# A change to a kernel

A Trainium2 kernel in raw Bass for eight cores. Each change is traced through the code before it is run; then its result is given, and at the end why.

## The inputs

From the reference program:

~~~python
D_MODEL = 1024
BATCH = 32
SEQ = 2048
DEPTH = 1
DEC_BATCH = 32
DEC_SEQ = 16
PAST_LEN = 2048
CHUNK = 64
LRU_WIDTH = D_MODEL // 2
ATTN_WIDTH = D_MODEL - LRU_WIDTH
HEAD_DIM = 64
N_HEADS = ATTN_WIDTH // HEAD_DIM
N_LRU_BLOCKS = 8
LRU_BLOCK = LRU_WIDTH // N_LRU_BLOCKS
CONV_WIDTH = 4
LRU_C = 8.0
LEFT_CHUNKS = 8
BAND = (LEFT_CHUNKS + 1) * CHUNK
MAX_REL = 128
D_FF = ((8 * D_MODEL // 3 + 255) // 256) * 256
IN_COLS = 2 * LRU_WIDTH + 3 * ATTN_WIDTH
EPS = 1e-6
CACHE_ROWS = min(LEFT_CHUNKS * CHUNK, PAST_LEN)
def setup_inputs(seed: int = 0) -> dict:
    key = jax.random.key(seed)
    ks = jax.random.split(key, 24)
    f32 = jnp.float32
    def nrm(k, shape, s):
        return s * jax.random.normal(k, shape, f32)
    u = jax.random.uniform(ks[14], (DEPTH, LRU_WIDTH), f32, 0.9, 0.999)
    s = u ** (1.0 / LRU_C)
    lam = jnp.log(s) - jnp.log1p(-s)
    return {
        'x_prompt': nrm(ks[0], (BATCH, SEQ, D_MODEL), 1.0),
        'x_sample': nrm(ks[1], (DEC_BATCH, DEC_SEQ, D_MODEL), 1.0),
        'state_conv': nrm(ks[2], (DEPTH, DEC_BATCH, CONV_WIDTH - 1, LRU_WIDTH), 1.0),
        'state_lru': nrm(ks[3], (DEPTH, DEC_BATCH, LRU_WIDTH), 0.5),
        'cache_k': nrm(ks[4], (DEPTH, DEC_BATCH, CACHE_ROWS, N_HEADS, HEAD_DIM), 1.0),
        'cache_v': nrm(ks[5], (DEPTH, DEC_BATCH, CACHE_ROWS, N_HEADS, HEAD_DIM), 1.0),
        'norm_mix': 1.0 + nrm(ks[6], (DEPTH, D_MODEL), 0.05),
        'w_in': nrm(ks[7], (DEPTH, D_MODEL, IN_COLS), D_MODEL ** -0.5),
        'conv_w': nrm(ks[8], (DEPTH, CONV_WIDTH, LRU_WIDTH), CONV_WIDTH ** -0.5),
        'conv_b': nrm(ks[9], (DEPTH, LRU_WIDTH), 0.02),
        'lru_wa': nrm(ks[10], (DEPTH, N_LRU_BLOCKS, LRU_BLOCK, LRU_BLOCK), LRU_BLOCK ** -0.5),
        'lru_ba': nrm(ks[11], (DEPTH, LRU_WIDTH), 0.02),
        'lru_wx': nrm(ks[12], (DEPTH, N_LRU_BLOCKS, LRU_BLOCK, LRU_BLOCK), LRU_BLOCK ** -0.5),
        'lru_bx': nrm(ks[13], (DEPTH, LRU_WIDTH), 0.02),
        'lru_lambda': lam,
        'rel_bias': nrm(ks[15], (DEPTH, N_HEADS, 2 * MAX_REL + 1), 0.1),
        'norm_lru_out': 1.0 + nrm(ks[16], (DEPTH, LRU_WIDTH), 0.05),
        'norm_attn_out': 1.0 + nrm(ks[17], (DEPTH, ATTN_WIDTH), 0.05),
        'w_out': nrm(ks[18], (DEPTH, D_MODEL, D_MODEL), D_MODEL ** -0.5),
        'norm_ffn': 1.0 + nrm(ks[19], (DEPTH, D_MODEL), 0.05),
        'w_gate': nrm(ks[20], (DEPTH, D_MODEL, D_FF), D_MODEL ** -0.5),
        'w_up': nrm(ks[21], (DEPTH, D_MODEL, D_FF), D_MODEL ** -0.5),
        'w_down': nrm(ks[22], (DEPTH, D_FF, D_MODEL), D_FF ** -0.5),
        'norm_final': 1.0 + nrm(ks[23], (D_MODEL,), 0.05),
    }
~~~

## The kernel

This version passes the check below. Parts that the changes do not touch are left out, as marked.

~~~python
import numpy as np
from contextlib import ExitStack
import concourse.bass as bass
import concourse.mybir as mybir
from concourse.bass_utils import run_bass_kernel_spmd
F32 = mybir.dt.float32
BF16 = mybir.dt.bfloat16
AF = mybir.ActivationFunctionType
ALU = mybir.AluOpType
D = 1024
LW = 512
DFF = 2816
# ... lines 13 to 28 left out
NSLOTS = 66
NCAST = 14
SS1, R1, SS2, R2, SS3, R3, SSA, SL0, RL, SCA = (0, 4, 8, 12, 16, 20, 24, 28, 32, 36)
# ... lines 32 to 34 left out
def tiles_of(NSEQ, SEQ, NS, DSEQ):
    NT = SEQ // 512
    tiles = []
    for s in range(NSEQ):
        for t in range(NT):
            tiles.append(dict(kind="p", s=s, t=t, nb=4, nr=128, ntok=512, nseg=1, L=512, last=(t == NT - 1),
                              row0=s * SEQ + t * 512, woff=(t % 2) * 512, vblk=[(4 * t + b) % 8 for b in range(4)]))
    tiles.append(dict(kind="s", s=0, t=0, nb=1, nr=NS * DSEQ, ntok=NS * DSEQ, nseg=NS, L=DSEQ, last=True, row0=0,
                      woff=512, vblk=[4]))
    return tiles
def casts_of(late_k):
    gu = [(g, i) for i in range(NF // 2) for g in "gu"]
    order = [("in", i) for i in (0, 2, 1, 3, 4, 5, 6, 7)] + [("v", 0), ("v", 1)] + [("out", i) for i in range(4)]
    ks, dn = [("k", 0), ("k", 1)], [("dn", half, i) for half in range(2) for i in range(6)]
    return order + (gu + dn + ks if late_k else gu[:16] + ks + gu[16:] + dn)
# ... lines 50 to 65 left out
def rounds_of(T, NS):
    us = units_of(T, NS)
    if T["kind"] == "s":
        return [[i, i + 1] for i in range(0, len(us), 2)] + [[]]
    out = []
    for i, (m, hg, kb, fst, lst) in enumerate(us):
        if fst or len(out[-1]) == 3:
            out.append([])
        out[-1].append(i)
    return out + [[]]
def plan_of(T, NS):
    plan = [[] for _ in range(NSLOTS)]
    def put(s, *step):
        plan[s].append(step)
# ... lines 80 to 86 stand in the diff
    for b in range(T["nb"]):
        put(34 + b if prompt else 24, "v", b)
# ... lines 89 to 96 stand in the diff
        for sq in range(NS):
            for half in range(2):
                put(25 + 7 * sq + half, "ckx", sq, half)
                put(26 + 7 * sq + half, "ck", sq, half)
            for i in range(4):
                put((28, 30, 31, 32)[i] + 7 * sq, "att", 4 * sq + i)
            put(29 + 7 * sq, "cv", sq, 0)
            put(30 + 7 * sq, "cv", sq, 1)
        put(54, "att", 4 * NS)
        put(55, "att", 4 * NS + 1)
        put(56, "sqA", 0)
    l = 0 if prompt else 10
    for pr in range(2):
        for q in range(2):
            c = 2 * pr + q
            put(l + (19, 29)[pr] + q, "conv", c)
            put(l + (21, 31)[pr] + q, "ucb", c)
            put(l + (21, 28)[pr] + q, "gelA", c)
            put(l + (23, 30)[pr] + q, "gelB", c)
# ... lines 116 to 122 stand in the diff
        put(18, "state")
    for b in range(T["nb"]):
        s = 39 + 4 * b if prompt else 56
        put(s, "sca", b)
        put(s + 1, "yab", b)
        put(s + 2, "tA", b)
        put(s + 3, "o", b, 0)
        put(s + 4 if prompt else s + 3, "o", b, 1)
# ... lines 131 to 136 stand in the diff
    dt = lambda n, s, k="ExternalInput", d=F32: nc.dram_tensor(n, s, d, kind=k).ap()
    xp = dt("x_prompt", [NSEQ * SEQ, D])
    xs = dt("x_sample", [NS * DSEQ, D])
    state_conv = dt("state_conv", [NS, 3, LW])
# ... lines 141 to 173 left out
    ext = dt("ext", [8, 400], "Internal")
    tiles = tiles_of(NSEQ, SEQ, NS, DSEQ)
    J = len(tiles)
    BLK, UN, GRP, KV, LAST = [0], [0], [0], [0], [0]
    for T in tiles:
# ... lines 179 to 190 left out
    fturn, mturn, mpos, xturn, fn, mn, mlast = {}, {}, {}, {}, [0] * 4, [0] * 3, 0
# ... lines 192 to 201 left out
    xload_at = {}
    for p in range(J + 2):
        for s in range(NSLOTS):
            now += 1
            if p >= 2 and s < tiles[p - 2]["nb"]:
                xturn["n3", p - 2, s] = len(xturn)
            if p < J and 5 <= s < 5 + tiles[p]["nb"]:
                xload_at[p, s - 5] = now
            if 1 <= p <= J:
# ... lines 211 to 215 left out
                else:
                    if ck[2] == 0:
                        for b in range(tiles[j]["nb"]):
                            take_f(("d", j, ck[1], b), b)
                    if ck[2] % 2 == 0:
                        i = ck[2] // 2
                        f_loads.append([(j, "dn", ck[1], i), 10 * j + 5 * ck[1] + i + 1 if i < 5 else
                                        ("d", j, ck[1], tiles[j]["nb"] - 1), now + (1 if i < 5 else 0)])
            for step in mix(p, s):
                nbank = 3 if tiles[p]["kind"] == "p" else 2
                kind, a = step[0], step[1:]
                if kind in ("t1", "t2", "tA", "in", "v", "k", "ssl", "o", "ck"):
# ... lines 228 to 231 left out
                elif kind == "att":
                    for i in rounds[p][a[0]]:
                        take_m(("s", p, i), nbank)
                if kind in ("sq1", "sq2"):
                    xturn["t" + kind[2], p, a[0]] = len(xturn)
                if kind == "ckx":
                    xturn["ck", p, a[0], a[1]] = len(xturn)
                if kind == "in" and a[0] % 2 == 0:
                    m_loads.append([(p, "in", a[0] // 2), ("in", p, a[0] + 1)])
                if kind in ("v", "k") and a[0] == 0:
                    for half in range(2):
                        m_loads.append([(p, kind, half), (kind, p, tiles[p]["nb"] - 1)])
                if kind == "o" and a == (0, 0):
                    for half in range(4):
                        m_loads.append([(p, "out", half), ("o", p, tiles[p]["nb"] - 1, 1)])
    xorder = list(xturn)
    casts = casts_of(SEQ >= 1536)
    cast_no = {key: i for i, key in enumerate(casts)}
    cast_at = cast_slots(len(casts))
    castpos = lambda key: NSLOTS * cast_at[cast_no[key]][0] + cast_at[cast_no[key]][1] + 9
    fslot = {l[0]: i for i, l in enumerate(f_loads)}
    mslot = {l[0]: i for i, l in enumerate(m_loads)}
# ... lines 254 to 260 stand in the diff
        for half in range(2):
            order += [(slot0 + (28 + 7 * (sq - 1) + half if sq else 10), 2, half, ("ck", sq, half)),
                      (slot0 + (31 + 7 * (sq - 1) + half if sq else 10), 3, half, ("cv", sq, half))]
    order = [o[3] for o in sorted(order, key=lambda o: o[:3])]
    with ExitStack() as es:
        sb = lambda n, s, d=F32: es.enter_context(nc.sbuf_tensor(n, s, d))
        sem = lambda n: es.enter_context(nc.semaphore(n))
        fw = sb("fw", [128, NFW, 2048], BF16)
        mw = sb("mw", [128, NMW, 2048], BF16)
        X = sb("X", [128, 2, 4, D])
# ... lines 271 to 284 left out
        xsb = sb("xsb", [128, 2, D], BF16)
# ... lines 286 to 289 left out
        gfin = sb("gfin", [128, D])
        gw = sb("gw", [128, 2, 4, 128], BF16)
        ident = sb("ident", [128, 128], BF16)
# ... lines 293 to 295 left out
        st = sb("st", [128, 96])
# ... lines 297 to 305 left out
        CB = lambda c: cst[:, 16 + c: 17 + c]
        HBA = lambda c: cst[:, 20 + c: 21 + c]
        HBX = lambda c: cst[:, 24 + c: 25 + c]
        C8 = lambda c: cst[:, 28 + c: 29 + c]
        HC8 = lambda c: cst[:, 32 + c: 33 + c]
        EM05 = cst[:, 40:41]
        EP05 = cst[:, 41:42]
        s_x = [sem("x%d" % b) for b in range(4)]
        s_ext, s_bias, s_gfin, g_mask = sem("ext"), sem("bias"), sem("gfin"), sem("g_mask")
        s_cast = [sem("cast%d" % i) for i in range(NCAST)]
        w_in_r = w_in.rearrange("(k p) c -> p k c", p=128)
        w_out_r = w_out.rearrange("(k p) c -> p k c", p=128)
        w_gu_r = {"g": w_gate.rearrange("(k p) c -> p k c", p=128), "u": w_up.rearrange("(k p) c -> p k c", p=128)}
        w_d_r = w_down.rearrange("(k p) c -> p k c", p=128)
        def scratch(key):
            kind, *i = key
# ... lines 322 to 346 left out
        identf, turnf = scr[:, 0, 0:128], scr[:, 0, 128:256]
        rows, cols = scr[0:64, 0, 256:384], scr[0:64, 0, 384:512]
        E8 = scr[0:8, 1, :]
        u_rows, u_misc, u_e8, u_cols, u_cst, u_gains = (sem("u_" + n) for n in ("rows", "misc", "e8", "cols", "cst", "gains"))
        u_clr, u_gst, u_id, u_half, u_lam, u_ext = (sem("u_" + n) for n in ("clr", "gst", "id", "half", "lam", "ext"))
# ... lines 352 to 354 left out
                     (norm_mix, 32), (norm_ffn, 40), (norm_lru_out, 48), (norm_attn_out, 52)]]
        def setup_sync(sp):
            for w, r in vectors[5:]:
                if r == 32:
                    sp.wait_ge(u_clr, 1)
                sp.dma_start(out=rows[r:r + w.shape[0], :], in_=w).then_inc(u_rows, 16)
            for b in range(4):
                sp.dma_start(out=X[:, 0, b, :], in_=xp[b * 128:(b + 1) * 128, :]).then_inc(s_x[b], 16)
            sp.wait_ge(u_ext, 2)
            sp.dma_start(out=ext, in_=E8[:, 0:400]).then_inc(s_ext, 16)
        def setup_gpsimd(g):
            for n in range(4):
                cast(g, n)
            g.memset(gst[:], 0.0).then_inc(u_gst, 1)
            g.memset(scr[:, 0, 0:256], 0.0).then_inc(u_id, 1)
            g.wait_ge(u_id, 1)
            g.affine_select(out=identf[:], in_=identf[:], pattern=[[-1, 128]], compare_op=ALU.not_equal, fill=1.0,
# ... lines 372 to 387 left out
        def setup_vector(v):
# ... lines 389 to 393 left out
            v.tensor_scalar(out=E8[:, 0:257], in0=E8[:, 0:257], scalar1=E8[:, 256:257], scalar2=8.0, op0=ALU.subtract,
                            op1=ALU.mult).then_inc(u_ext, 1)
# ... lines 396 to 398 left out
            for q in range(4):
                ch = slice(32 * q, 32 * q + 32)
                v.tensor_copy(out=gains[ch, :, :].rearrange("p g k -> p (g k)"), in_=cols[32:64, 32 * q:32 * q + 24]
                              ).then_inc(u_gains, 1)
                v.tensor_copy(out=cst[ch, 0:20], in_=cols[0:32, 32 * q:32 * q + 20])
                v.tensor_scalar(out=cst[ch, 20:28], in0=cols[0:32, 32 * q + 20:32 * q + 28], scalar1=0.5, scalar2=None,
                                op0=ALU.mult)
                v.tensor_copy(out=cst[ch, 44:48], in_=cols[0:32, 32 * q + 28:32 * q + 32]).then_inc(u_cst, 1)
            v.wait_ge(u_id, 3)
            v.tensor_copy(out=ident[:], in_=identf[:])
            v.tensor_copy(out=turned[:], in_=turnf[:])
            v.wait_ge(u_lam, 2)
            v.tensor_scalar(out=cst[:, 28:32], in0=cst[:, 44:48], scalar1=-8.0, scalar2=None, op0=ALU.mult)
            v.tensor_scalar(out=cst[:, 32:36], in0=cst[:, 44:48], scalar1=-4.0, scalar2=None, op0=ALU.mult)
        def setup_scalar(a):
            a.dma_start(out=E8[:, 0:257], in_=rel_bias).then_inc(u_e8, 16)
            for w, r in vectors[:5]:
# ... lines 416 to 421 left out
            a.dma_start(out=gfin[:], in_=bass.AP(tensor=norm_final.tensor, offset=0, ap=[[0, 128], [1, D]])
                        ).then_inc(s_gfin, 16)
            a.wait_ge(u_cst, 4)
            a.activation(out=cst[:, 44:48], in_=cst[:, 44:48], func=AF.Exp, scale=-1.0).then_inc(u_lam, 1)
            a.wait_ge(u_lam, 1)
            a.activation(out=cst[:, 44:48], in_=cst[:, 44:48], func=AF.Ln, bias=1.0).then_inc(u_lam, 1)
        block = es.enter_context(nc.Block())
        s_f = [sem("f%d" % i) for i in range(NFW)]
        s_m = [sem("m%d" % i) for i in range(NMW)]
        s_y = [sem("y%d" % b) for b in range(4)]
        s_k, s_v, s_state, s_tail = sem("k"), sem("v"), sem("state"), sem("tail")
        s_ck, s_cv = [sem("ck%d" % h) for h in range(2)], [sem("cv%d" % h) for h in range(2)]
        f_filled = [sem("f_filled%d" % i) for i in range(4)]
        f_taken = [sem("f_taken%d" % i) for i in range(4)]
        m_filled = [sem("m_filled%d" % i) for i in range(3)]
        m_taken = [sem("m_taken%d" % i) for i in range(3)]
        p_pv, p_dn = sem("p_pv"), sem("p_dn")
        a_sq1, a_ucb, a_gsq, a_e1, a_e2, a_tg, a_sqrt, a_sqA, a_sq2, a_tanh, a_sq3, a_cv = (
# ... lines 440 to 448 stand in the diff
        bank = lambda key: mturn[key][0]
        fbank = lambda key: fturn[key][0]
        V = lambda T, c, k: tmp[:, c % 2, k - 1, 0:T["ntok"]]
        yv = lambda c: gbuf[:, c, :].bitcast(BF16)[:, 0:512]
# ... lines 453 to 456 left out
        xpar = (J - 1) % 2
        cstK = lambda half: X[:, xpar, 1 + half, :].rearrange("p (c f) -> p c f", c=2)
        cstV = lambda half: X[:, xpar, 3, :].rearrange("p (c f) -> p c f", c=2) if half == 0 else ya[:, 1:3, :]
# ... lines 460 to 479 left out
        def wait_xsb(e, key):
            i = xturn[key] - 2
            if i >= 0:
                old = xorder[i]
                if old[0] == "n3":
                    e.wait_ge(a_sq3, BLK[old[1]] + old[2] + 1)
                else:
                    wait_filled(e, old)
        @block.tensor
        def _(pe):
            def free(key):
                if mturn[key][1]:
                    pe.wait_ge(m_taken[mturn[key][0]], mturn[key][1])
                return mturn[key][0]
            def f_free(key):
                if fturn[key][1]:
                    pe.wait_ge(f_taken[fturn[key][0]], fturn[key][1])
# ... lines 497 to 501 left out
            def transposes(key, signal, at, nr):
                pe.wait_ge(signal, at)
                t = free(key)
                q = xturn[key] % 2
                for k in range(8):
                    i = pe.transpose(out=bf8(t)[:, k, 0:nr], in_=xsb[0:nr, q, k * 128:(k + 1) * 128],
                                     identity=ident[0:nr, 0:nr])
                i.then_inc(m_filled[t], 1)
            def feed_forward(j, s):
                T = tiles[j]
                nb, nr, TS, ck = T["nb"], T["nr"], slice(0, T["ntok"]), chunk(j, s)
                if ck[0] in "gu":
                    f = ck[1]
                    if s == 0:
                        for b in range(nb):
# ... lines 517 to 544 left out
            def project(p, T, m):
                TS = slice(0, T["ntok"])
                if m == (8 if T["kind"] == "s" else 0):
                    for b in range(T["nb"]):
                        wait_taken(pe, ("t1", p, b))
# ... lines 550 to 567 left out
            def gates(p, T, c):
                TS = slice(0, T["ntok"])
# ... lines 570 to 574 left out
            def squares(p, T, pr):
                nr = T["nr"]
                pe.wait_ge(g_y2, 4 * p + 2 * pr + 2)
# ... lines 578 to 583 left out
            def scores(p, T, u):
                m, hg, kb, _, _ = units[p][u]
                t = free(("s", p, u))
                if T["kind"] == "p":
                    nk, kcol, qs, ncol = 128, ((4 * T["t"] + m - 4 + kb) % 8) * 128, slice(m * 128, (m + 1) * 128), 128
                    kbi = {3: 0, 4: 1}.get(kb)
                    bias = None if kbi is None else biasT[:, kbi, hg * 4:hg * 4 + 4, :]
                elif m < NS:
                    nk, kcol, qs, ncol = 128, kb * 128, slice(m * 16, m * 16 + 16), 16
                    bias = biasT[:, 0, hg * 4:hg * 4 + 4, 0:16] if kb == 3 else None
                else:
                    nk, kcol, qs, ncol = 64, 512, slice(0, 64), 64
                    bias = biasN[:, hg * 4:hg * 4 + 4, :]
# ... lines 597 to 630 left out
            def attention(p, T, i):
                if i == 0:
                    pe.wait_ge(g_mask, 1)
# ... lines 634 to 644 left out
            def y_transposes(p, T, b):
                nr = T["nr"]
                pe.wait_ge(d_yab, BLK[p] + b + 1)
                t = free(("tA", p, b))
                for hp in range(4):
                    i = pe.transpose(out=bf8(t)[:, hp, 0:nr], in_=yab[0:nr, b % 2, hp * 128:(hp + 1) * 128],
                                     identity=ident[0:nr, 0:nr])
                i.then_inc(m_filled[t], 1)
            def out(p, T, b, half):
                nr = T["nr"]
                if b == 0 and half == 0:
                    pe.wait_ge(g_yl, 4 * p + 4)
# ... lines 657 to 668 left out
            for p in range(J + 1):
                for s in range(NSLOTS):
                    if p:
                        feed_forward(p - 1, s)
# ... lines 673 to 679 stand in the diff
                            rows(p, T, kind, a[0])
                        elif kind == "ga":
                            gates(p, T, a[0])
                        elif kind == "ssl":
# ... lines 684 to 686 left out
                        elif kind == "att":
# ... lines 688 to 692 left out
                        elif kind == "t2":
                            transposes(("t2", p, a[0]), d_xs2, BLK[p] + a[0] + 1, T["nr"])
        @block.scalar
        def _(a):
            setup_scalar(a)
            def feed_forward(j, s):
                ck, TS = chunk(j, s), slice(0, tiles[j]["ntok"])
                if ck[0] == "g":
# ... lines 701 to 704 left out
                    a.activation(out=scr[:, f % 2, TS], in_=psF[fbank(("g", j, f))][:, TS], func=AF.Tanh,
                                 scale=0.5).then_inc(a_tanh, 1)
            def square3(j, b):
                nr, q = tiles[j]["nr"], xturn["n3", j, b] % 2
                for half in range(2):
                    wait_ftaken(a, ("d", j, half, b))
                wait_xsb(a, ("n3", j, b))
                a.activation(out=xsb[0:nr, q, :], in_=X[0:nr, j % 2, b, :], func=AF.Square,
                             accum_out=st[0:nr, SS3 + b:SS3 + b + 1]).then_inc(a_sq3, 1)
            def square1(p, T, b):
                nr, q = T["nr"], xturn["t1", p, b] % 2
                a.wait_ge(s_x[b], 16 * (p + 1))
                wait_xsb(a, ("t1", p, b))
                a.activation(out=xsb[0:nr, q, :], in_=X[0:nr, p % 2, b, :], func=AF.Square,
                             accum_out=st[0:nr, SS1 + b:SS1 + b + 1]).then_inc(a_sq1, 1)
            def project(p, T, m):
                TS, c, t = slice(0, T["ntok"]), m % 4, bank(("in", p, m))
                wait_filled(a, ("in", p, m))
                if m < 4:
                    if p:
                        a.wait_ge(g_hist, 4 * (p - 1) + c + 1)
# ... lines 726 to 729 left out
                elif m < 8:
                    if p:
                        wait_filled(a, ("o", p - 1, tiles[p - 1]["nb"] - 1, 1))
# ... lines 733 to 740 left out
            def rows(p, T, which, b):
# ... lines 742 to 748 left out
                if T["last"]:
                    if which == "k" or T["kind"] == "s":
                        a.wait_ge(d_yab, BLK[p])
                    else:
                        a.wait_ge(g_hist, 4 * p + 4)
                    a.activation(out=kvst(T, which, b), in_=psM[t][0:nr, :], func=AF.Copy).then_inc(m_taken[t], 1)
            def conv_copy(p, T, c):
                TS = slice(0, T["ntok"])
# ... lines 757 to 760 left out
            def gelu_square(p, T, c):
                TS = slice(0, T["ntok"])
# ... lines 763 to 766 left out
            def gelu_tanh(p, T, c):
                a.wait_ge(g_g2, 4 * p + c + 1)
                a.activation(out=V(T, c, 1), in_=V(T, c, 1), func=AF.Tanh).then_inc(a_tg, 1)
            def gates(p, T, c):
                TS = slice(0, T["ntok"])
# ... lines 772 to 774 left out
                a.activation(out=V(T, c, 1), in_=psM[tr][:, TS], func=AF.Tanh, bias=HBA(c),
                             scale=0.5).then_inc(m_taken[tr], 1)
                wait_filled(a, ("ga", p, c, 1))
                if 4 * p + c - 1 > 0:
                    a.wait_ge(g_yl, 4 * p + c - 1)
                a.activation(out=V(T, c, 2), in_=psM[ti][:, TS], func=AF.Tanh, bias=HBX(c),
                             scale=0.5).then_inc(m_taken[ti], 1)
                wait_taken(a, ("ga", p, c, 0))
                a.activation(out=V(T, c, 3), in_=V(T, c, 1), func=AF.Exp, bias=HC8(c), scale=HC8(c)).then_inc(a_e1, 1)
                a.wait_ge(a_e1, 4 * p + c + 1)
                a.activation(out=V(T, c, 1), in_=V(T, c, 1), func=AF.Exp, bias=C8(c), scale=C8(c)).then_inc(a_e2, 1)
            def root(p, T, c):
                a.wait_ge(a_e2, 4 * p + c + 1)
                a.activation(out=V(T, c, 1), in_=V(T, c, 1), func=AF.Sqrt, bias=0.25, scale=-0.25).then_inc(a_sqrt, 1)
# ... lines 789 to 801 left out
            def exponentials(p, T, u):
                U, t, m = UN[p] + u, bank(("s", p, u)), units[p][u][0]
                wait_filled(a, ("s", p, u))
                if T["kind"] == "p":
                    if U >= 4:
                        a.wait_ge(p_pv, U - 3)
                    if units[p][u][2]:
                        a.activation(out=pT[:, U % 4, :], in_=psM[t][:], func=AF.Exp, scale=0.125).then_inc(m_taken[t], 1)
                    else:
# ... lines 811 to 813 left out
                        a.activation(out=pv[64:128, :, 64:128], in_=sv[64:128, :, 64:128], func=AF.Exp,
                                     scale=0.125).then_inc(m_taken[t], 1)
                else:
                    sv = psM[t][:].rearrange("p (j q) -> p j q", j=4)
                    pv = pT[:, U % 4, 0:256].rearrange("p (j q) -> p j q", j=4)
                    if m < NS:
                        a.wait_ge(g_z, u + 1)
                        a.activation(out=pv[:, :, m * 16:m * 16 + 16], in_=sv[:, :, 0:16], func=AF.Exp,
                                     scale=0.125).then_inc(m_taken[t], 1)
                    else:
                        a.wait_ge(p_pv, U - 3)
                        a.activation(out=pv[0:64, :, :], in_=sv[0:64, :, 0:64], func=AF.Exp,
                                     scale=0.125).then_inc(m_taken[t], 1)
            def square_y(p, T, b):
                nr = T["nr"]
                a.wait_ge(d_fin, GRP[p] + 2 * b + 2)
                if BLK[p] + b >= 1:
                    a.wait_ge(a_sqA, BLK[p] + b)
                a.activation(out=yab[0:nr, b % 2, :], in_=ya[0:nr, b, :], func=AF.Square,
                             accum_out=st[0:nr, SSA + b:SSA + b + 1]).then_inc(a_sqA, 1)
            def square2(p, T, b):
# ... lines 835 to 838 left out
                a.activation(out=xsb[0:nr, q, :], in_=X[0:nr, p % 2, b, :], func=AF.Square,
                             accum_out=st[0:nr, SS2 + b:SS2 + b + 1]).then_inc(a_sq2, 1)
            for p in range(J + 2):
                for s in range(NSLOTS):
                    if p >= 2 and s < tiles[p - 2]["nb"]:
# ... lines 844 to 876 left out
        def _(v):
            setup_vector(v)
            def feed_forward(j, s):
                T, ck, TS = tiles[j], chunk(j, s), slice(0, tiles[j]["ntok"])
                nb, nr = T["nb"], T["nr"]
                if ck[0] == "u":
# ... lines 883 to 885 left out
                    v.scalar_tensor_tensor(out=s0, in0=s0, scalar=1.0, in1=psF[tg][:, TS], op0=ALU.add,
                                           op1=ALU.mult).then_inc(f_taken[tg], 1)
                    wait_ftaken(v, ("g", j, f))
                    wait_ffilled(v, ("u", j, f))
                    v.scalar_tensor_tensor(out=hT[:, f, TS], in0=s0, scalar=0.5, in1=psF[tu][:, TS], op0=ALU.mult,
                                           op1=ALU.mult).then_inc(f_taken[tu], 1)
# ... lines 892 to 898 left out
            def final(j, b):
                nr = tiles[j]["nr"]
                v.wait_ge(s_gfin, 16)
                v.wait_ge(g_r3, BLK[j] + b + 1)
                v.scalar_tensor_tensor(out=X[0:nr, j % 2, b, :], in0=X[0:nr, j % 2, b, :], scalar=st[0:nr, R3 + b:R3 + b + 1],
                                       in1=gfin[0:nr, :], op0=ALU.mult, op1=ALU.mult).then_inc(d_y, 1)
            def scale(key, rcol, ready, at, done, par, nr, b):
                v.wait_ge(ready, at)
                v.tensor_scalar(out=xsb[0:nr, xturn[key] % 2, :], in0=X[0:nr, par, b, :],
                                scalar1=st[0:nr, rcol + b:rcol + b + 1], scalar2=None, op0=ALU.mult).then_inc(done, 1)
            def gained(key, dst, gain, nr, b):
# ... lines 910 to 912 left out
                v.tensor_tensor(out=dst[:, :, b * 128:b * 128 + nr], in0=bf8(t)[:, 0:n, 0:nr],
                                in1=gain.unsqueeze(2).to_broadcast([128, n, nr]),
                                op=ALU.mult).then_inc(m_taken[t], 1)
            def conv(p, T, c):
# ... lines 917 to 919 left out
                if T["kind"] == "s":
                    v.wait_ge(g_si, 3 * ((NS + 1) // 2))
                if 4 * p + c - 1 > 0:
                    v.wait_ge(d_yl, 4 * p + c - 1)
                    v.wait_ge(g_hp, 4 * p + c - 1)
# ... lines 925 to 931 left out
            def gelu(p, T, c):
                TS = slice(0, T["ntok"])
                v.wait_ge(a_tg, 4 * p + c + 1)
                v.scalar_tensor_tensor(out=gbuf[:, c, TS], in0=V(T, c, 1), scalar=1.0, in1=gbuf[:, c, TS], op0=ALU.add,
                                       op1=ALU.mult).then_inc(d_gl, 1)
            def gate(p, T, c):
                wait_taken(v, ("ga", p, c, 1))
                v.wait_ge(d_cv, 16 * p + 4 * c + 4)
                v.scalar_tensor_tensor(out=V(T, c, 2), in0=V(T, c, 2), scalar=1.0, in1=V(T, c, 4), op0=ALU.add,
                                       op1=ALU.mult).then_inc(d_iu, 1)
            def scan(p, T, c):
                TS = slice(0, T["ntok"])
# ... lines 944 to 946 left out
                v.tensor_tensor(out=V2, in0=V2, in1=V1, op=ALU.mult).then_inc(d_b, 1)
                v.wait_ge(d_b, 4 * p + c + 1)
                if p:
                    v.wait_ge(g_hp, 4 * (p - 1) + c + 1)
# ... lines 951 to 956 left out
                v.scalar_tensor_tensor(out=V2, in0=gbuf[:, c, TS], scalar=0.5, in1=V4, op0=ALU.mult,
                                       op1=ALU.mult).then_inc(d_yl, 1)
            def tail(p, T):
                v.wait_ge(g_w, GW[p + 1])
# ... lines 961 to 966 left out
            def sum_squares(p, T, pr):
                nb, nr, t = T["nb"], T["nr"], bank(("ssl", p, pr))
                wait_filled(v, ("ssl", p, pr))
                if pr == 0:
                    v.tensor_scalar(out=st[0:nr, SL0:SL0 + nb], in0=psM[t][0:nr, 0:nb], scalar1=1.0 / LW, scalar2=EPS,
                                    op0=ALU.mult, op1=ALU.add).then_inc(m_taken[t], 1)
                else:
                    wait_taken(v, ("ssl", p, 0))
                    v.scalar_tensor_tensor(out=st[0:nr, TLC:TLC + nb], in0=psM[t][0:nr, 0:nb], scalar=1.0 / LW,
                                           in1=st[0:nr, SL0:SL0 + nb], op0=ALU.mult, op1=ALU.add).then_inc(m_taken[t], 1)
            def finish(p, T, u):
# ... lines 978 to 989 left out
                v.tensor_tensor(out=ya[0:nq, b, hg * 256:(hg + 1) * 256].rearrange("p (h d) -> p h d", h=4),
                                in0=ov[:, :, 0:64], in1=r.unsqueeze(2).to_broadcast([nq, 4, 64]),
                                op=ALU.mult).then_inc(d_fin, 1)
            def scale_y(p, T, b):
                nr = T["nr"]
                v.wait_ge(g_sca, BLK[p] + b + 1)
                if b >= 2:
                    wait_filled(v, ("tA", p, b - 2))
                v.tensor_scalar(out=yab[0:nr, b % 2, :], in0=ya[0:nr, b, :], scalar1=st[0:nr, SCA + b:SCA + b + 1],
                                scalar2=None, op0=ALU.mult).then_inc(d_yab, 1)
            def residual(p, T, b, half):
                nr, t = T["nr"], bank(("o", p, b, half))
                xh = X[0:nr, p % 2, b, half * 512:(half + 1) * 512]
                wait_filled(v, ("o", p, b, half))
                v.scalar_tensor_tensor(out=xh, in0=psM[t][0:nr, :], scalar=st[0:nr, RL + b:RL + b + 1], in1=xh,
                                       op0=ALU.mult, op1=ALU.add).then_inc(m_taken[t], 1)
            def cached_keys(p, sq, half):
                q = xturn["ck", p, sq, half] % 2
                v.wait_ge(s_ck[half], 16 * (sq + 1))
                wait_xsb(v, ("ck", p, sq, half))
                v.tensor_copy(out=xsb[:, q, :].rearrange("p (cb f) -> p cb f", cb=2), in_=cstK(half)).then_inc(d_ck, 1)
            for p in range(J + 2):
                for s in range(NSLOTS):
                    if (p, s) == (0, 18):
                        v.wait_ge(u_misc, 16 * 4)
                        v.tensor_copy(out=gw[:], in_=gst[:])
                    if 1 <= p <= J:
                        feed_forward(p - 1, s)
                    if p >= 2 and 1 <= s <= tiles[p - 2]["nb"]:
# ... lines 1019 to 1027 stand in the diff
                        elif kind == "gelB":
                            gelu(p, T, x[0])
                        elif kind == "ga":
                            gate(p, T, x[0])
                        elif kind == "scan":
                            scan(p, T, x[0])
                        elif kind == "ssl":
# ... lines 1035 to 1041 left out
                        elif kind == "att" and x[0]:
# ... lines 1043 to 1050 left out
                        elif kind == "xs2":
                            scale(("t2", p, x[0]), R2, g_r2, BLK[p] + x[0] + 1, d_xs2, p % 2, T["nr"], x[0])
# ... lines 1053 to 1057 left out
        def _(g):
            setup_gpsimd(g)
            def rsqrt(nr, ss, tc, rc, ready, at, mid, done):
                g.wait_ge(ready, at)
                g.tensor_scalar(out=st[0:nr, tc:tc + 1], in0=st[0:nr, ss:ss + 1], scalar1=1.0 / D, scalar2=EPS, op0=ALU.mult,
                                op1=ALU.add).then_inc(mid, 1)
                g.wait_ge(mid, at)
                g.tensor_tensor(out=st[0:nr, rc:rc + 1], in0=st[0:nr, tc:tc + 1], in1=EM05[0:nr, :], op=ALU.pow).then_inc(done, 1)
            def store(j, b):
                T = tiles[j]
                nr, r0 = T["nr"], T["row0"] + b * 128
# ... lines 1069 to 1074 stand in the diff
                    if c == 0 and LAST[p]:
                        g.wait_ge(d_tail, LAST[p])
                    if T["kind"] == "s":
                        g.wait_ge(g_si, 3 * ((NS + 1) // 2))
                    for sg in range(T["nseg"]):
                        g.tensor_copy(out=tails[:, sg // 2, CV(sg):CV(sg) + 12].rearrange("p (j c) -> p j c", c=4)[:, :, c],
                                      in_=uv(T, c)[:, sg, T["L"]:T["L"] + 3]).then_inc(g_w, 1)
                if T["kind"] == "p":
                    g.wait_ge(d_cv, 16 * p + 4 * c + 4)
                    if T["last"]:
                        g.memset(upre[:, c, 0:3], 0.0).then_inc(g_hist, 1)
                    else:
                        g.tensor_copy(out=upre[:, c, 0:3], in_=upre[:, c, 512:515]).then_inc(g_hist, 1)
# ... lines 1088 to 1095 left out
            def gelu_poly(p, T, c):
                V1 = V(T, c, 1)
                g.wait_ge(a_gsq, 4 * p + c + 1)
                g.tensor_scalar(out=V1, in0=V1, scalar1=C1, scalar2=C0, op0=ALU.mult, op1=ALU.add).then_inc(g_g1, 1)
                g.wait_ge(g_g1, 4 * p + c + 1)
                g.tensor_tensor(out=V1, in0=V1, in1=gbuf[:, c, 0:T["ntok"]], op=ALU.mult).then_inc(g_g2, 1)
            def after_scan(p, T, c):
# ... lines 1103 to 1105 left out
                if T["last"]:
                    for sg in range(nseg):
                        g.tensor_copy(out=tails[:, sg // 2, HV(sg) + c:HV(sg) + c + 1],
                                      in_=seg(T, V4)[:, sg, L - 1:L]).then_inc(g_w, 1)
                    g.memset(hprev[:, c, 0:1], 0.0).then_inc(g_hp, 1)
                else:
                    g.tensor_copy(out=hprev[:, c, 0:1], in_=V4[:, T["ntok"] - 1:T["ntok"]]).then_inc(g_hp, 1)
                g.wait_ge(d_yl, 4 * p + c + 1)
                if c >= 2:
                    wait_filled(g, ("ssl", p, 0))
                elif p:
                    wait_filled(g, ("ssl", p - 1, 1))
                V2 = V(T, c, 2)
                g.tensor_tensor(out=y2[:, c % 2, TS], in0=V2, in1=V2, op=ALU.mult).then_inc(g_y2, 1)
                g.tensor_scalar(out=yv(c)[:, TS], in0=V2, scalar1=gains[:, 2, c:c + 1], scalar2=None,
                                op0=ALU.mult).then_inc(g_yl, 1)
            def lru_scale(p, T):
                nb, nr = T["nb"], T["nr"]
                wait_taken(g, ("ssl", p, 1))
                g.tensor_tensor(out=st[0:nr, RL:RL + nb], in0=st[0:nr, TLC:TLC + nb],
                                in1=EM05[0:nr, :].to_broadcast([nr, nb]), op=ALU.pow).then_inc(g_rl, 1)
                g.tensor_tensor(out=st[0:nr, SQL:SQL + nb], in0=st[0:nr, TLC:TLC + nb],
                                in1=EP05[0:nr, :].to_broadcast([nr, nb]), op=ALU.pow).then_inc(g_sql, 1)
            def attention_scale(p, T, b):
                nr, n = T["nr"], BLK[p] + b + 1
                g.wait_ge(a_sqA, n)
                g.tensor_scalar(out=st[0:nr, TAC + b:TAC + b + 1], in0=st[0:nr, SSA + b:SSA + b + 1], scalar1=1.0 / LW,
                                scalar2=EPS, op0=ALU.mult, op1=ALU.add).then_inc(g_ta, 1)
                g.wait_ge(g_ta, n)
                g.tensor_tensor(out=st[0:nr, SCA + b:SCA + b + 1], in0=st[0:nr, TAC + b:TAC + b + 1], in1=EM05[0:nr, :],
                                op=ALU.pow).then_inc(g_sa, 1)
                g.wait_ge(g_sa, n)
                g.wait_ge(g_sql, p + 1)
                g.tensor_tensor(out=st[0:nr, SCA + b:SCA + b + 1], in0=st[0:nr, SCA + b:SCA + b + 1],
                                in1=st[0:nr, SQL + b:SQL + b + 1], op=ALU.mult).then_inc(g_sca, 1)
# ... lines 1141 to 1146 left out
            def state(p):
                g.wait_ge(d_st, 1)
                g.wait_ge(g_hist, 4 * p)
                g.wait_ge(g_hp, 4 * p)
                g.wait_ge(s_v, 16 * KV[p])
                for kb in range((NS + 1) // 2):
                    for s2 in range(2):
                        sg = 2 * kb + s2
                        g.tensor_copy(out=upre[:, :, sg * 19:sg * 19 + 3],
                                      in_=tails[:, kb, CV(sg):CV(sg) + 12].rearrange("p (j c) -> p c j", c=4)).then_inc(g_si, 1)
                    g.tensor_copy(out=hprev[:, :, 2 * kb:2 * kb + 2],
                                  in_=tails[:, kb, 24:32].rearrange("p (s c) -> p c s", s=2)).then_inc(g_si, 1)
            def clear(p, u):
                U = UN[p] + u
                g.wait_ge(p_pv, U - 3)
                g.memset(pT[:, U % 4, 0:256], 0.0).then_inc(g_z, 1)
            def bias_tables():
                g.wait_ge(s_ext, 16)
                for i, base in enumerate([129, 1]):
                    g.dma_start(out=biasT[:, i, :, :],
                                in_=bass.AP(tensor=ext.tensor, offset=base, ap=[[1, 128], [400, 8], [1, 128]])).then_inc(s_bias, 16)
                for s in range(4):
                    g.dma_start(out=biasN[16 * s:16 * s + 16, :, 48 - 16 * s:64 - 16 * s],
                                in_=bass.AP(tensor=ext.tensor, offset=113, ap=[[1, 16], [400, 8], [1, 16]])).then_inc(s_bias, 16)
            for p in range(J + 2):
                for s in range(NSLOTS):
                    if (p, s) == (0, 14):
                        bias_tables()
                    if (p, s) == (0, 33):
                        g.wait_ge(s_bias, 16 * 6)
                        g.memset(biasT[0:64, 1, :, 0:64], NEG).then_inc(g_mask, 1)
                    if (p, s) in cast_at:
                        cast(g, cast_at.index((p, s)))
                    if p >= 2 and s < tiles[p - 2]["nb"]:
                        n = BLK[p - 2] + s + 1
# ... lines 1182 to 1191 stand in the diff
                            rows(p, T, kind, x[0])
                        elif kind == "gelA":
                            gelu_poly(p, T, x[0])
                        elif kind == "scan":
# ... lines 1196 to 1198 left out
                        elif kind == "att" and T["kind"] == "s":
# ... lines 1200 to 1208 left out
                        elif kind == "sq2":
                            rsqrt(T["nr"], SS2 + x[0], T2C + x[0], R2 + x[0], a_sq2, BLK[p] + x[0] + 1, g_t2, g_r2)
            for b in range(4):
                g.wait_ge(s_y[b], 16 * (J if b == 0 else J - 1))
            g.wait_ge(s_tail, 16 * 8 * (LAST[J - 1] + (NS + 1) // 2))
            g.wait_ge(s_k, 16 * KV[J])
            g.wait_ge(s_v, 16 * KV[J])
        @block.sync
        def _(sp):
            setup_sync(sp)
            for what, *x in order:
                if what == "f":
                    (j, kind, *at), _, _ = f_loads[x[0]]
                    if x[0] >= NFW:
                        last = f_loads[x[0] - NFW][1]
                        if isinstance(last, int):
                            sp.wait_ge(p_dn, last)
                        else:
                            wait_ffilled(sp, last)
                    w = scratch((kind, *at))
                    if j == 0:
                        sp.wait_ge(s_cast[cast_no[kind, *at] % NCAST], 16 * (cast_no[kind, *at] // NCAST + 1))
                    sp.dma_start(out=fw[:, x[0] % NFW, 0:w.shape[1]], in_=w).then_inc(s_f[x[0] % NFW], 16)
                elif what == "m":
                    (p, kind, i), _ = m_loads[x[0]]
                    if x[0] >= NMW:
                        wait_filled(sp, m_loads[x[0] - NMW][1])
# ... lines 1236 to 1249 stand in the diff
                    for src, dst in tail_views(state_conv, state_lru, NS):
                        sp.dma_start(out=dst, in_=src).then_inc(s_state, 16)
                elif what == "ck":
                    sq, half = x
                    if sq:
                        sp.wait_ge(d_ck, 2 * (sq - 1) + half + 1)
                    elif J >= 3:
                        sp.wait_ge(s_y[1 + half], 16 * (J - 2))
                    sp.dma_start(out=cstK(half), in_=cache_k[sq][half * 256:(half + 1) * 256, :].rearrange("(c p) f -> p c f", p=128)
                                 ).then_inc(s_ck[half], 16)
                elif what == "cv":
                    sq, half = x
                    if sq:
                        sp.wait_ge(a_cv, 4 * (sq - 1) + 2 * half + 2)
                    elif half == 0 and J >= 3:
                        sp.wait_ge(s_y[3], 16 * (J - 2))
                    elif half == 1:
                        sp.wait_ge(d_yab, BLK[J - 1])
                    sp.dma_start(out=cstV(half), in_=cache_v[sq][half * 256:(half + 1) * 256, :].rearrange("(c p) f -> p c f", p=128)
# ... lines 1269 to 1271 left out
def kernel(**inputs):
    NC = 8
    B, SEQ, _ = inputs["x_prompt"].shape
    DB, DSEQ, _ = inputs["x_sample"].shape
    NSEQ = B // NC
    NS = DB // NC
# ... lines 1278 to 1311 left out
~~~

## The check

Each version is built for the chip and then run in the instruction-level simulator with its race detector on. The run must end, and the outputs must be finite and agree with the reference within bounds. A version can fail by a data race, a semaphore race, a deadlock, NaN or inf, wrong values, a read of memory that it has not written, or a refusal by the build. The simulator fills memory that was never written with NaN and refuses most reads of bytes that still belong to an earlier tile.

## Change 1, to the kernel above

~~~diff
--- before.py
+++ after.py
@@ -80,7 +80,6 @@
     prompt = T["kind"] == "p"
     for b in range(T["nb"]):
         put(10 + b, "sq1", b)
-        put(11 + b, "xs1", b)
         put(13 + b, "t1", b)
     for i, m in enumerate(IN_ORDER[T["kind"]]):
         put(18 + i if prompt else 16 + i + 4 * (i >= 8), "in", m)
@@ -89,8 +88,6 @@
         if T["last"]:
             put(19 + b if prompt else 24, "k", b)
     if prompt:
-        for i in range(len(rounds_of(T, NS))):
-            put(34 + i, "att", i)
         for m in range(4):
             put(39 + 4 * m, "sqA", m)
     else:
@@ -116,7 +113,7 @@
             put(l + (24, 32)[pr] + q, "ga", c)
             put(l + (26, 34)[pr], "root", c)
             put(l + (27, 35)[pr] + q, "scan", c)
-        put(l + (31, 39)[pr], "ssl", pr)
+        put(l + (33 if prompt else 31, 39)[pr], "ssl", pr)
     put(l + 39, "rl")
     put(l + 38, "tail")
     if not prompt:
@@ -131,6 +128,10 @@
         put(s + 5, "sq2", b)
         put(s + 7, "xs2", b)
         put(s + 8, "t2", b)
+    if prompt:
+        for i in range(len(rounds_of(T, NS))):
+            first = [step for step in plan[34 + i] if step[0] in ("v", "o")]
+            plan[34 + i] = first + [("att", i)] + [step for step in plan[34 + i] if step[0] not in ("v", "o")]
     return plan
 def build(NSEQ, SEQ, NS, DSEQ=16):
     nc = bass.Bass("TRN2", target_bir_lowering=False)
@@ -254,7 +255,6 @@
     order = [(max(f_loads[i - NFW][2] if i >= NFW else 0, castpos(f_loads[i][0][1:]) if f_loads[i][0][0] == 0 else 0), 1,
               i, ("f", i)) for i in range(len(f_loads))]
     order += [(mpos[m_loads[i - NMW][1]] if i >= NMW else 0, 0, i, ("m", i)) for i in range(len(m_loads))]
-    order += [(xload_at[p, b] if p >= 1 else 0, -1, b, ("x", p, b)) for p, b in xload_at if p]
     slot0 = xload_at[J - 1, 0] - 5
     order += [(slot0 + 5, -2, 0, ("state",))]
     for sq in range(NS):
@@ -440,9 +440,9 @@
             sem("a_" + n) for n in ("sq1", "ucb", "gsq", "e1", "e2", "tg", "sqrt", "sqA", "sq2", "tanh", "sq3", "cv"))
         d_xs1, d_cv, d_iu, d_gl, d_b, d_scan, d_yl, d_rc, d_fin, d_ssl, d_yab, d_xs2, d_y, d_ck, d_tail, d_st = (
             sem("d_" + n) for n in ("xs1", "conv", "iu", "gl", "b", "scan", "yl", "rc", "fin", "ssl", "yab", "xs2", "y", "ck", "tail", "st"))
-        g_t1, g_r1, g_hist, g_g1, g_g2, g_hp, g_y2, g_rl, g_sql, g_ta, g_sa, g_sca, g_t2, g_r2, g_t3, g_r3, g_z, g_w, g_si, g_yl = (
+        g_t1, g_r1, g_hist, g_g1, g_g2, g_hp, g_y2, g_rl, g_sql, g_ta, g_sa, g_sca, g_t2, g_r2, g_t3, g_r3, g_z, g_w, g_si, g_yl, g_xs1 = (
             sem("g_" + n) for n in ("t1", "r1", "hist", "g1", "g2", "hp", "y2", "rl", "sql", "ta", "sa", "sca", "t2",
-                                    "r2", "t3", "r3", "z", "w", "si", "yl"))
+                                    "r2", "t3", "r3", "z", "w", "si", "yl", "xs1"))
         uv = lambda T, c: upre[:, c, 0:T["nseg"] * (3 + T["L"])].rearrange("p (s l) -> p s l", s=T["nseg"])
         seg = lambda T, V: V.rearrange("p (s l) -> p s l", s=T["nseg"])
         bf8 = lambda bank: psM[bank][:].bitcast(BF16).rearrange("p (k c) -> p k c", k=8)
@@ -673,7 +673,7 @@
                     for kind, *a in mix(p, s):
                         T = tiles[p]
                         if kind == "t1":
-                            transposes(("t1", p, a[0]), d_xs1, BLK[p] + a[0] + 1, T["nr"])
+                            transposes(("t1", p, a[0]), g_xs1, BLK[p] + a[0] + 1, T["nr"])
                         elif kind == "in":
                             project(p, T, a[0])
                         elif kind in ("v", "k"):
@@ -1019,9 +1019,7 @@
                         final(p - 2, s - 1)
                     for kind, *x in mix(p, s):
                         T = tiles[p]
-                        if kind == "xs1":
-                            scale(("t1", p, x[0]), R1, g_r1, BLK[p] + x[0] + 1, d_xs1, p % 2, T["nr"], x[0])
-                        elif kind == "t1":
+                        if kind == "t1":
                             gained(("t1", p, x[0]), actT, gains[:, 0, :], T["nr"], x[0])
                         elif kind == "conv":
                             conv(p, T, x[0])
@@ -1069,6 +1067,12 @@
                 g.wait_ge(d_y, BLK[j] + b + 1)
                 g.dma_start(out=(y_prompt if T["kind"] == "p" else y_sample)[r0:r0 + nr, :],
                             in_=X[0:nr, j % 2, b, :]).then_inc(s_y[b], 16)
+            def load_x(p, T, b):
+                if p >= 2:
+                    g.wait_ge(s_y[b], 16 * (p - 1))
+                r0 = T["row0"] + b * 128
+                g.dma_start(out=X[0:T["nr"], p % 2, b, :], in_=(xp if T["kind"] == "p" else xs)[r0:r0 + T["nr"], :]
+                            ).then_inc(s_x[b], 16)
             def history(p, T, c):
                 if T["last"]:
                     wait_taken(g, ("in", p, c))
@@ -1182,10 +1186,16 @@
                         rsqrt(tiles[p - 2]["nr"], SS3 + s, T3C + s, R3 + s, a_sq3, n, g_t3, g_r3)
                     if p >= 2 and 1 <= s <= tiles[p - 2]["nb"]:
                         store(p - 2, s - 1)
+                    if 1 <= p < J and 5 <= s < 5 + tiles[p]["nb"]:
+                        load_x(p, tiles[p], s - 5)
                     for kind, *x in mix(p, s):
                         T = tiles[p]
                         if kind == "sq1":
                             rsqrt(T["nr"], SS1 + x[0], T1C + x[0], R1 + x[0], a_sq1, BLK[p] + x[0] + 1, g_t1, g_r1)
+                            g.wait_ge(g_r1, BLK[p] + x[0] + 1)
+                            g.tensor_scalar(out=xsb[0:T["nr"], xturn["t1", p, x[0]] % 2, :], in0=X[0:T["nr"], p % 2, x[0], :],
+                                            scalar1=st[0:T["nr"], R1 + x[0]:R1 + x[0] + 1], scalar2=None,
+                                            op0=ALU.mult).then_inc(g_xs1, 1)
                         elif kind == "conv":
                             history(p, T, x[0])
                         elif kind in ("v", "k"):
@@ -1236,14 +1246,6 @@
                     if p == min(q for q in range(J) if (q, kind, i) in mslot):
                         sp.wait_ge(s_cast[cast_no[kind, i] % NCAST], 16 * (cast_no[kind, i] // NCAST + 1))
                     sp.dma_start(out=mw[:, x[0] % NMW, :], in_=scratch((kind, i))).then_inc(s_m[x[0] % NMW], 16)
-                elif what == "x":
-                    p, b = x
-                    T = tiles[p]
-                    if p >= 2:
-                        sp.wait_ge(s_y[b], 16 * (p - 1))
-                    r0 = T["row0"] + b * 128
-                    sp.dma_start(out=X[0:T["nr"], p % 2, b, :], in_=(xp if T["kind"] == "p" else xs)[r0:r0 + T["nr"], :]
-                                 ).then_inc(s_x[b], 16)
                 elif what == "state":
                     sp.wait_ge(s_tail, 16 * 8 * LAST[J - 1])
                     sp.wait_ge(d_tail, LAST[J - 1])
~~~

### Trace

1. Hunks in order.
- `plan_of`: the `xs1` step at slot 11+b goes.
- The prompt `att` puts go from their place before `sqA`.
- `ssl` for pr=0 moves from slot 31 to 33 on prompt tiles; pr=1 stays at 39.
- At the end of the plan, `att` i is inserted in slot 34+i after any `v` or `o` and before all else.
- The `("x", p, b)` entries leave the sync `order`.
- New semaphore `g_xs1`.
- PE `t1` waits on `g_xs1` in place of `d_xs1`.
- Vector loses the `xs1` scale.
- GpSimd gets `load_x` (writes X, waits `s_y`, increments `s_x`).
- GpSimd `sq1` gets the scale into `xsb`.
- Sync loses its `x` branch.

2. The scale on GpSimd: are the operands legal and written? It takes float32 `X`, a `[nr,1]` scalar from `st`, and a bf16 `xsb` output, all in SBUF. The Trainium skill (PSUM page) bars GpSimd only from PSUM. `after_scan` already runs the same shape of instruction, `g.tensor_scalar(out=yv(c)..., scalar1=gains[:, 2, c:c + 1]`, with a bf16 output. `R1+b` is written just before by `rsqrt`, which ends `.then_inc(done, 1)` with done = `g_r1`, and `g.wait_ge(g_r1, BLK[p] + x[0] + 1)` stands between. For p=0, b=0 that is 1; for b=3 it is 4; one increment per block keeps the count exact.

3. Is the `xsb` slot free when GpSimd writes it? The scale itself has no `wait_xsb`. ACT `square1` calls `wait_xsb(a, ("t1", p, b))` and writes the same slot as its junk output, then increments `a_sq1`. GpSimd waits `a_sq1` at BLK[p]+b+1 inside `rsqrt` and only then scales. So ACT's write and the older reader of the slot are both ordered before it. The next user, two turns on, calls `wait_filled` for the `t1` key, and PE fills that key only after `g_xs1` reached BLK[p]+b+1. The slot is closed on both sides.

4. X against the new reader. `square1` waits `s_x[b]` at 16*(p+1) before `a_sq1`, so the load precedes the GpSimd read. The later writer is Vector's `residual`, waiting on `o` from PE. PE did `t1` earlier in its own order, after `g_xs1`, so the read is done. Overwriting `R1+b` for tile p+1 happens on GpSimd itself, after `a_sq1` of p+1, which chains back through the transposes that waited on this scale.

5. Does the scale lengthen a wait chain into a cycle? Run b=2: GpSimd at slot 12 waits `a_sq1`; ACT at slot 12 waits for the fill of `t1` b=0; PE at slot 13 needs `g_xs1` for b=0, produced by GpSimd at slot 10. GpSimd already made that `a_sq1` wait for its `rsqrt`, so its only new wait is on its own `g_r1`. No path turns back to GpSimd beyond slot 12 in the printed lines.

6. `load_x`, first trips. Tile 0 is still loaded by `setup_sync`, giving `s_x[b]` 16. For p=1 there is no wait in `load_x`, and X parity 1 has no earlier user. Could tile 1's increments help meet ACT's wait for 16? DMA engines finish independently, so that would be a semaphore race. By slot (1, 5+b) GpSimd has passed its slot 10+b of p=0, where it waited `a_sq1`; ACT increments that only after its `s_x[b]` wait of 16. Thus the first wait has already passed. The same argument with `a_sq1` of p-1 holds for each later load.

7. `load_x`, middle and last. For p=2, b=0: `store(0, 0)` is issued at (2,1), the load at (2,5) waits `s_y[0]` at 16. That is p-1 = 1 store of tile 0. The store of tile 1 comes at (3,1), so no other increment can fill the count. For the sample tile p=J-1, nb=1: one load for b=0, waiting 16*(J-2), the stores of tiles 0 to J-3. ACT then needs 16*J, which J loads give. The store is earlier in the same GpSimd stream and its `d_y` wait has passed, so the load cannot block it.

8. The removed sync branch carried only the `s_y` wait, which moved with the copy. Do later sync copies lean on it? `ck` at sq=0 has its own `sp.wait_ge(s_y[1 + half], 16 * (J - 2))` when J>=3, and `cv` half 0 waits `s_y[3]`; half 1 waits `d_yab`. Those cover X parity `xpar` blocks 1 to 3 explicitly. `xload_at` is still used for `slot0`, so that name is alive.

9. `ssl` at 33. Its producer is `after_scan` for c=0,1 at slots 27 and 28; `squares` waits `g_y2` at 4p+2. `after_scan` for c=2 at slot 35 depends on it, `wait_filled(g, ("ssl", p, 0))`. Slot 33 is before 35 on PE, so the fill comes first. `y2[:, c % 2]` is overwritten only behind that wait. Vector's pr=1 sum at 39 reads `SL0` after `wait_taken(v, ("ssl", p, 0))`. The `ga` c=3 step in slot 33 now follows `ssl`; `gates` waits `g_yl` at 4p+2, produced by slot 28 work.

10. The reorder of `att`. Before, `att` already followed `v` and preceded `sqA` and everything put later; `in`, `k` and `t1` lie below slot 34. So only `o` changes, in slots 42, 43, 46, 47 and 50 for a full tile. With five units per group, a prompt tile has 16 rounds plus the empty one: 17 slots, 34 to 50, inside 66. `mturn` is built from the same `mix` order that PE, ACT and Vector run, so bank turns follow the change.

11. Can `o` ahead of `att` deadlock? Slot 42: PE `o` (0,0) needs `tA` of slot 41, `g_yl` at 4p+4 and a free bank. Scores of the previous round hold banks until `exponentials`, where unit U waits `p_pv` at U-3. Take a round of units U-3 to U-1: its last exp needs the PV of unit U-5, in the round before, whose PV PE does in the previous `att` by the pipeline of 16 rounds plus an empty one. The body of `attention` is only partly printed, so this rests on that pipeline. Vector then runs `residual` before `finish`, matching PE's order. `residual` of (0,0) needs neither this slot's PV nor its exps.

12. Other steps in those slots. Slot 46: `xs2` for b=0 now follows `o` (1,0); slot 50: `xs2` for b=1 now follows `o` (2,0); slot 47: `t2` for b=0 follows `o` (1,1) and `att` 13; slots 43 and 47: `sca` follows `o`. `o` of block b depends on `tA` b from the slot before its first half, so none of those is its producer. `sqA` m at slot 39+4m still follows `att` 4m+5 (for m=3 the last one, `att` 16), while its last `finish` comes at round 4m+4.

13. Leftovers. `d_xs1` is still created, but no printed line waits on it; left-out lines cannot be checked. One semaphore is added to the printed families. `d_xs1` used to make PE's `t1` also follow Vector's stream; the bank turn is still guarded by `m_taken` in `free`, so that implicit order is not needed there.

14. Weighing. No fault was found in the printed lines. The riskiest new access is GpSimd's write into `xsb` without its own slot wait; the `a_sq1` wait in `rsqrt`, behind ACT's `wait_xsb`, closes it. The mixed issuers of `s_x` are closed by the same `a_sq1`. The residual risk lies in hidden lines of `attention` and of the dispatch. The forecast is a pass.

Verdict before the run: it passes the check (chance of passing: 83 in 100).

### Result

The version failed with a data race.

~~~text
RaceCondition: Single-core race (core 0)
READ(ident) without proper synchronization with prior op WRITE(ident) which is DVE instruction #23, but this READ is only synchronized with DVE instructions through #22.
Prior Instruction I-29576 : DVE TensorCopy out=[dt.bfloat16@ident_set:[[128, 128], [1, 128]]] in=[dt.float32@scr_set:[[1024, 128], [1, 128]]] 
Current Instruction I-47 :  PE Matmult out=[dt.bfloat16@psM1_set:[[1024, 128], [1, 128]]] in=[dt.bfloat16@ident_set:[[128, 128], [1, 128]], dt.bfloat16@xsb_set:[[2048, 128], [1, 128]]] start_tensor_calc=True stop_tensor_calc=True is_transpose=True tile_size=(128, 128) tile_position=(0, 0) 
~~~

## Trying a fix

The message names PE's first `t1` transpose: it reads `ident` as identity and `xsb` as data. The write is the DVE copy `v.tensor_copy(out=ident[:], in_=identf[:])`, DVE instruction #23; PE is ordered only behind DVE through #22. That copy in `setup_vector` signals nothing. Before the change PE waited on `d_xs1`, raised by Vector's own scale after its setup, so the same wait covered `ident`. The change replaced it by `g_xs1`; GpSimd's scale follows `g_r1` and `a_sq1`, and neither orders the copy. Step 13 weighed this lost order only for banks. A repair must give PE an order behind the copy, and once is enough. A semaphore on the copy keeps the scale on GpSimd. `turned` is likely read only after `wait_taken` on `t1`, which lies behind Vector's setup.

~~~diff
--- before.py
+++ after.py
@@ -349,5 +349,6 @@
         E8 = scr[0:8, 1, :]
         u_rows, u_misc, u_e8, u_cols, u_cst, u_gains = (sem("u_" + n) for n in ("rows", "misc", "e8", "cols", "cst", "gains"))
-        u_clr, u_gst, u_id, u_half, u_lam, u_ext = (sem("u_" + n) for n in ("clr", "gst", "id", "half", "lam", "ext"))
+        u_clr, u_gst, u_id, u_half, u_lam, u_ext, u_ident = (
+            sem("u_" + n) for n in ("clr", "gst", "id", "half", "lam", "ext", "ident"))
         vectors = [(conv_w.rearrange("j (c p) -> (j c) p", p=128), 0)]
         vectors += [(w.rearrange("(c p) -> c p", p=128), r) for w, r in
@@ -406,5 +407,5 @@
                 v.tensor_copy(out=cst[ch, 44:48], in_=cols[0:32, 32 * q + 28:32 * q + 32]).then_inc(u_cst, 1)
             v.wait_ge(u_id, 3)
-            v.tensor_copy(out=ident[:], in_=identf[:])
+            v.tensor_copy(out=ident[:], in_=identf[:]).then_inc(u_ident, 1)
             v.tensor_copy(out=turned[:], in_=turnf[:])
             v.wait_ge(u_lam, 2)
@@ -667,4 +668,5 @@
                                   start=(k == 0), stop=(k == 7))
                 i.then_inc(m_filled[t], 1)
+            pe.wait_ge(u_ident, 1)
             for p in range(J + 1):
                 for s in range(NSLOTS):
~~~

The copy raises `u_ident` once, and PE waits for 1 before its loop, so every later read of `ident` is ordered behind it. Vector's printed setup waits on GpSimd, ACT and DMAs, not on PE, so no cycle is seen. One semaphore is added. After the setup, other engines' reads of `turned`, `gains` and Vector's columns of `cst` follow `gained` on Vector. What remains is a fault hidden by the first: a left-out line that leaned on `d_xs1`, or the moved `o` and `att`. Chance of passing: 82 in 100.

The patched version stopped with an error in the simulator.

~~~text
RuntimeError: Attempt to update semaphore #100 x0 in software dma but it must start at 0 and instead its value is 16
~~~

### A second try, on top of the first

The first fault is gone: the run no longer stops at `ident`, and another fault that it hid now shows. The message says that a software DMA updates semaphore #100, which holds 16 and had to start at 0. It also gives the name `x0`, which is `s_x[0]` in the code. `setup_sync` loads tile 0 from SP and raises each `s_x[b]` to 16; the change's `load_x` then gives the same semaphores increments from GpSimd, at (1, 5+b). The Trainium skill (DMA page) calls for a dedicated semaphore that is 0 at first DMA use. Steps 6 and 14 checked mixed issuers only for races. A repair can give each semaphore one issuer kind. Moving the setup loads to GpSimd leaves ACT's `16 * (p + 1)` unchanged; a second semaphore would split it. No other printed semaphore is shared that way.

~~~diff
--- before.py
+++ after.py
@@ -360,9 +360,9 @@
                     sp.wait_ge(u_clr, 1)
                 sp.dma_start(out=rows[r:r + w.shape[0], :], in_=w).then_inc(u_rows, 16)
-            for b in range(4):
-                sp.dma_start(out=X[:, 0, b, :], in_=xp[b * 128:(b + 1) * 128, :]).then_inc(s_x[b], 16)
             sp.wait_ge(u_ext, 2)
             sp.dma_start(out=ext, in_=E8[:, 0:400]).then_inc(s_ext, 16)
         def setup_gpsimd(g):
+            for b in range(4):
+                g.dma_start(out=X[:, 0, b, :], in_=xp[b * 128:(b + 1) * 128, :]).then_inc(s_x[b], 16)
             for n in range(4):
                 cast(g, n)
~~~

Each `s_x[b]` is now 0 at its first software DMA and is raised by GpSimd alone, 16 per tile, so every count stays as it was. The setup loads wait on nothing and precede the casts; the next load of a block still follows `a_sq1`, behind ACT's first wait. Risks are four more early software DMAs in the Pool queue's descriptor space, and a later race or deadlock in the moved `att` and `o` steps that the run had not reached. Chance of passing: 82 in 100.

The patched version passed the check.

The run confirms the two repairs together: `ident` is ordered before PE reads it, and GpSimd alone raises each `s_x[b]`; the patched version was not run on a chip. The patch cures both faults and keeps the scale and `load_x` on GpSimd. It gives up issuing the four setup loads from SP; they now stand before the first casts in the Pool queue. The pass with the race detector on bears out that `turned` is ordered in this run, though the lines that read it are left out. It also bears out that the refused semaphore was one of `s_x`, since the last patch changes only who issues their first loads; the message's `x0` names `s_x[0]`.

## Why change 1 failed

The first rule is that engines are ordered through semaphores, so a write with no increment needs cover from elsewhere, such as the increment of a later compute instruction in the same stream that the reader waits for, directly or through others. The Trainium skill (architecture overview) gives the independence of the engines. Before the change the increment of `d_xs1` stood later in Vector's stream than the copy into `ident`, and PE waited for it at every `t1`.

A chip would be exposed too: unsynchronized concurrent access to the same memory is a real hazard there. PE could transpose with an unfinished identity; how often was not run.

The second rule is the DMA page's: a semaphore used by DMAs is dedicated and must be 0 at its first DMA use, and the simulator holds software DMAs to it. Before the change SP issued every load that raises `s_x[b]`, so no software DMA touched it. Change 1 moved only the later loads to GpSimd and left the first ones with `setup_sync`.

The trace in hindsight. Step 13 went wrong. It noticed that "`d_xs1` used to make PE's `t1` also follow Vector's stream" and then declared "that implicit order is not needed there", having tested only the PSUM bank turn through `free`. Of the transpose's inputs, step 3 had checked `xsb`, but no step checked `ident`. The printed `transposes` names it, and the printed `setup_vector` shows Vector writing it with no `then_inc`.

Steps 6 and 14 missed the second fault. The order through `a_sq1` in step 6 is supported by the printed lines, but it answers only the question of a race; whether a software DMA may take up a semaphore that SP's loads had already raised was not asked. The first try's run refused it, and the patched version has one issuer for `s_x`.

Step 14's weighing falls with them: both faults stood in printed lines, not in the hidden lines of `attention` or of the dispatch where the residual risk was placed, and the forecast of a pass was wrong.

Step 10's "`o` changes, in slots 42, 43, 46, 47 and 50" omits 51, 54 and 55, which hold `o` too but lie outside the rounds at 34 to 50, so the list stands.

To carry over. When a producer step moves to another engine, list every operand of the consumer, setup constants included, that the old engine wrote earlier or had itself waited for, and find what still orders each: the old wait may have been the only thing ordering them. When a DMA moves to GpSimd, check also that its semaphore is still 0 at the first software DMA, with no setup load on it from another engine.
